# A change to a kernel

A Trainium2 kernel in raw Bass. Each change is traced through the code before it is run; then its result is given, and at the end why.

## The inputs

From the reference program:

~~~python
D_MODEL = 1024
BATCH = 1
SEQ = 256
DEPTH = 2
CHUNK = 64
NORM_EPS = 1e-6
A_HEAD_DIM = 64
A_WIDTH = D_MODEL // 2
A_HEADS = A_WIDTH // A_HEAD_DIM
A_DECAY_LORA = 64
A_ICLR_LORA = 64
A_VRES_LORA = 32
A_GATE_LORA = 128
A_GN_EPS = 64e-5
B_HEAD_DIM = 128
B_WIDTH = D_MODEL // 2
B_HEADS = B_WIDTH // B_HEAD_DIM
B_CONV = 4
EVEN_IN = 3 * A_WIDTH + 4 * B_WIDTH + 2 * B_HEADS
MIX_WIDTH = A_WIDTH + B_WIDTH
C_HEAD_DIM = 64
C_HEADS = D_MODEL // C_HEAD_DIM
C_WIDTH = C_HEADS * C_HEAD_DIM
C_WINDOW_CHUNKS = 8
C_MAX_REL = 256
D_FF = 4 * D_MODEL
PLE_DIM = 256
N_EVEN = (DEPTH + 1) // 2
N_ODD = DEPTH // 2
GRID_W = 64
CTX_LEN = 256
HEAD_DIM = 64
Q_BLOCK = 128
ROPE_THETA = 10000.0
EPS = 1e-6
MIX_HALF = D_MODEL // 2
NA_HEADS = MIX_HALF // HEAD_DIM
NA_WIN_R = 8
NA_WIN_C = 16
DA_VDIM = 2 * HEAD_DIM
DA_HEADS = MIX_HALF // DA_VDIM
GQA_Q_HEADS = MIX_HALF // HEAD_DIM
GQA_KV_HEADS = GQA_Q_HEADS // 4
HY_WIDTH = MIX_HALF
HY_EMB_DIM = 33
HY_FILTER_ORDER = 64
def setup_inputs(seed=0):
    out = dict(first_inputs(seed))
    for name, value in second_inputs(seed + 1).items():
        if name != "x":
            out[name + "_2"] = value
    return out
def setup_inputs(seed=0):
    import zlib
    import numpy as np
    out = dict(_drawn_inputs(seed))
    spreads = {}
    factors = {'rwkv_w1': 5.432,
     'rwkv_w2': 5.354,
     'rwkv_k_k': 3.618,
     'rwkv_ln_g': 2.963,
     'rwkv_ln_b': 6.437,
     'gdn_norm_g': 2.847,
     'attn_q_g': 8.0,
     'attn_k_g': 8.0,
     'ffn_conv_b_2': 8.0,
     'na_q_gain_2': 8.0,
     'na_k_gain_2': 8.0,
     'na_rpb_2': 200.0,
     'da_q_gain_2': 8.0,
     'da_k_gain_2': 8.0,
     'da_lambda_q1_2': 8.0,
     'da_lambda_k1_2': 6.979,
     'da_lambda_q2_2': 8.0,
     'da_lambda_k2_2': 8.0,
     'da_subln_gain_2': 6.721,
     'gqa_q_gain_2': 8.0,
     'gqa_k_gain_2': 8.0,
     'hy_conv_b_2': 5.446,
     'hy_freq_2': 8.0}
    for name, (base, spread) in spreads.items():
        noise = np.random.default_rng([zlib.crc32(name.encode()), seed]).standard_normal(out[name].shape)
        drawn = base * np.exp(spread * noise) if base else spread * noise
        out[name] = jnp.asarray(drawn.astype(out[name].dtype))
    for name, factor in factors.items():
        out[name] = (out[name] * factor).astype(out[name].dtype)
    return out
~~~

## The kernel

This version passes the check below. Parts that the changes do not touch are left out, as marked.

~~~python
from contextlib import ExitStack
import math
import numpy as np
import concourse.bass as bass
from concourse import mybir
ACT = mybir.ActivationFunctionType
ALU = mybir.AluOpType
AX = mybir.AxisListType
F32 = mybir.dt.float32
P = 128
D = 1024
KT = D // P
# ... lines 13 to 112 left out
def column_plan():
    at, out = 0, {}
    for name, n in (("mix0", 8), ("mix1", 8), ("ffn0", 8), ("ffn1", 8), ("mu_proj", 12), ("mu_keep", 12), ("mu_lora", 24),
                    ("w0", 4), ("a0", 4), ("k_k", 4), ("k_a", 4), ("r_k", 4), ("conv", 48), ("attn_q", 1), ("attn_k", 1),
                    ("c", 16), ("fconv_w0", 66), ("fconv_b0", 22), ("fconv_w1", 66), ("fconv_b1", 22),
                    ("na_q", 1), ("na_k", 1), ("da_q", 1), ("da_k", 1), ("lam", 4), ("subln", 1), ("gqa_q", 1), ("gqa_k", 1),
# ... lines 119 to 124 left out
    at, out = 0, {}
# ... lines 126 to 143 left out
    def one(self):
        self.n += self.by
        return self.by
    def wait_ge(self, sem, n):
        key = str(sem)
        if n > self.seen.get(key, 0):
            self.eng.wait_ge(sem, n)
            self.seen[key] = n
    def mark(self, *names):
        for name in names:
            self.marks[name] = (self.done, self.n)
def build(nc, T, out, counts):
    with ExitStack() as ctx:
# ... lines 157 to 160 left out
        tensor_done, scalar_done, vector_done = sem("tensor_done"), sem("scalar_done"), sem("vector_done")
# ... lines 162 to 183 left out
        arena = sb("arena", [P, AR])
# ... lines 185 to 208 left out
        SM = small
        block = ctx.enter_context(nc.Block())
        PLAN = weight_plan()
        WAT = {name: i for i, (name, _) in enumerate(PLAN)}
        SUMMED = {name for name, _ in PLAN if name.startswith(("down", "up", "cdown")) or name in ("qkv0", "qkv1", "qkv2", "qkv3","win3", "win4", "win0", "win1") or name.startswith("cup") and not name.endswith(".0")}
        def at(name):
            if name not in marks:
                unknown.add(name)
                return 0
            return marks[name][1]
# ... lines 219 to 232 left out
        def full(e, name):
            e.wait_ge(tensor_done, at(name))
            return PS[banks.get(name, 0)]
# ... lines 236 to 246 left out
        def pe_feature_block(wname, label, tok=SEQ, kt=KT, tiles=4, act_of=None, m0=0, col=None, after=None):
# ... lines 248 to 265 left out
        def pe_token_blocks(wnames, kts, label, lhs, tiles=2):
# ... lines 267 to 283 left out
        def pe_token_pair(names, label, lhs, ready={}, between={}):
# ... lines 285 to 301 left out
        def pe_tile_block(wname, label, banks_of, tiles, ready, between={}):
# ... lines 303 to 326 left out
        def pe_seven(label, chunks, lhs, SA, TB, ready, bank=None, between={}):
# ... lines 328 to 361 left out
        def dve_left_sums(label, n, a, S, bufs=2):
# ... lines 363 to 429 left out
        def pe_seven_rows(label, names, groups, S, T, act_of, n, seq=None, between={}):
# ... lines 431 to 438 left out
            for q, j in seq:
# ... lines 440 to 459 left out
                for i, m in enumerate(ms):
# ... lines 461 to 471 left out
        def dve_row_sums(label, q, names, cols, S, which, prev=None):
# ... lines 473 to 490 left out
        def dve_token_sums(label, h0, h1, T, parts=(0, 1, 2, 3)):
# ... lines 492 to 502 left out
        def act_seven_copy(label, q, j, dst):
            act.wait_ge(tensor_done, at(f"{label} p{q}.{j}"))
            activation(dst, PS[banks.get(f"{label} {'x' if j == 1 else 'z'}{q}", 0)][:, :], ACT.Copy).then_inc(scalar_done, act.one())
# ... lines 506 to 558 left out
        def pe_turn(label, srcs, b=None):
            ps = open_bank(label, b)
            for i, s in enumerate(srcs):
# ... lines 562 to 564 left out
        def copy_out(e, label, dst, src=None):
            ps = full(e, label)
            s = ps[:, :] if src is None else src(ps)
            if e is act:
                nc.scalar.activation(dst, s, ACT.Copy).then_inc(e.done, e.one())
# ... lines 570 to 573 left out
            if me != "pe":
                e.wait_ge(e.done, e.n)
            e.mark(f"{me} end {name}")
        tt = nc.vector.tensor_tensor
        ts = nc.vector.tensor_scalar
        stt = nc.vector.scalar_tensor_tensor
        activation = nc.scalar.activation
        SS = SM[:, 0:4]
        RS = SM[:, 4:8]
        def act_turn_all(label, tiles):
            for t in tiles:
                for h in range(2):
                    n = f"{label} turned {t}.{h}"
                    ps = full(act, n)
                    activation(HT[:, 4 * h:4 * h + 4, t * P:(t + 1) * P], ps[:, :].rearrange("p (k c) -> p k c", k=4), ACT.Copy).then_inc(scalar_done, act.one())
                    act.mark("read " + n)
                act.mark(f"{label} ready{t}")
        def dve_head_norm(label, src, sq, gains):
            dve.wait_ge(vector_done, dve.n)
            tt(sq, src, src, ALU.mult).then_inc(vector_done, dve.one())
            dve.wait_ge(vector_done, dve.n)
            dve.mark(label + " sq")
            dve.wait_ge(scalar_done, at(label + " root"))
            nc.vector.reciprocal(sq, sq).then_inc(vector_done, dve.one())
            dve.wait_ge(vector_done, dve.n)
            for a, b, g in gains:
                stt(src[:, a:b], src[:, a:b], g, sq[:, a:b], ALU.mult, ALU.mult).then_inc(vector_done, dve.one())
            dve.wait_ge(vector_done, dve.n)
            dve.mark(label + " normed")
        def pe_head_norm(label, sq, n, which="head_ones"):
            pe.wait_ge(vector_done, at(label + " sq"))
            for i in range(n):
                ps = open_bank(f"{label} ss{i}")
                mm(ps[:, :], K(which), sq[:, i * 512:(i + 1) * 512], True, True).then_inc(tensor_done, pe.one())
                pe.mark(f"{label} ss{i}")
        def act_head_norm(label, sq, n, scale, eps="eps"):
            for i in range(n):
                ps = full(act, f"{label} ss{i}")
                activation(sq[:, i * 512:(i + 1) * 512], ps[:, :], ACT.Sqrt, bias=K(eps), scale=scale).then_inc(scalar_done, act.one())
                act.mark(f"read {label} ss{i}")
            act.wait_ge(scalar_done, act.n)
            act.mark(label + " root")
        def pe_pairs(label, steps, PB, between={}):
            n = len(steps)
            for i in range(n + 3):
                if i < n:
                    u = steps[i]
                    ps = [open_bank(f"{label} s{i}.{s}", (2 * i + s) % 4) for s in range(2)]
                    last = [None, None]
                    for pair in zip(*u["scores"]):
                        for s, (a, b, q, k) in enumerate(pair):
                            last[s] = mm(ps[s][:, a:b], q, k, True, not u["table"])
                    for pair in zip(*u["table"]):
                        for s, (a, b, table) in enumerate(pair):
                            last[s] = mm(ps[s][:, a:b], K("ident"), table, False, True)
                    for s in range(2):
                        last[s].then_inc(tensor_done, pe.one())
                        pe.mark(f"{label} s{i}.{s}")
                    if i in between:
                        between[i]()
                if 2 <= i < n + 2:
                    j = i - 2
                    u = steps[j]
                    for s in range(1 if u["lam"] else 2):
                        pe.wait_ge(vector_done, at(f"{label} p{j}.{s}"))
                        ps = open_bank(f"{label} pt{j}.{s}", u["turn_bank"][s])
                        for c, a in enumerate(u["turn"]):
                            last = nc.tensor.transpose(ps[:, c * P:(c + 1) * P], PB[:, j % 3, s, a:a + P], K("ident"))
                        last.then_inc(tensor_done, pe.one())
                        pe.mark(f"{label} pt{j}.{s}")
                    pe.mark(f"{label} turned{j}")
                if i >= 3 and steps[i - 3]["pv"]:
                    j = i - 3
                    u = steps[j]
                    pe.wait_ge(scalar_done, at(f"{label} pt out{j}.0"))
                    if not u["lam"]:
                        pe.wait_ge(vector_done, at(f"{label} pt out{j}.1"))
                    ps = open_bank(f"{label} o{j}", u["out_bank"])
                    for r, m, a, b, l, x, first, stop in u["pv"]:
                        last = mm(ps[r:r + m, a:b], l, x, first, stop)
# ... lines 654 to 660 stand in the diff
                if i < n:
                    u, st = steps[i], pair_stats(i)
                    np_ = len(u["parts"])
                    if i >= 3:
                        act.wait_ge(tensor_done, at(f"{label} turned{i - 3}"))
                    for s in range(2):
                        ps = full(act, f"{label} s{i}.{s}")
                        act.wait_ge(vector_done, at(f"{label} max{i}.{s}"))
                        for p, (a, b) in enumerate(u["parts"]):
                            c = s * np_ + p
                            src, sign = (PB[:, i % 3, s, a:b], -1.0) if u["added"] else (ps[:, a:b], 1.0)
                            activation(PB[:, i % 3, s, a:b], src, ACT.Exp, bias=st[:, c:c + 1], scale=sign,
                                       accum_out=st[:, 4 + c:5 + c]).then_inc(scalar_done, act.one())
                        act.mark(f"{label} e{i}.{s}")
                        if not u["added"]:
                            act.mark(f"read {label} s{i}.{s}")
                    if i in between:
                        between[i]()
                if 2 <= i < n + 2:
                    j = i - 2
                    u = steps[j]
                    if u["free"] is not None:
                        act.wait_ge(tensor_done, at(f"{label} o{u['free']}"))
                    copy_out(act, f"{label} pt{j}.0", u["pt"][0], u["view"])
                    act.mark(f"{label} pt out{j}.0")
# ... lines 686 to 694 stand in the diff
                    for s in range(2):
                        ps = full(dve, f"{label} s{i}.{s}")
                        if u["added"]:
                            if i >= 3:
                                dve.wait_ge(tensor_done, at(f"{label} turned{i - 3}"))
                            for p, ((a, b), table) in enumerate(zip(u["parts"], u["added"][s])):
                                c = s * np_ + p
                                nc.vector.tensor_tensor_reduce(PB[:, i % 3, s, a:b], ps[:, a:b], table, -1.0, 3e38, ALU.add, ALU.min,
                                                               st[:, c:c + 1]).then_inc(vector_done, dve.one())
                            dve.mark(f"read {label} s{i}.{s}")
                        else:
                            w = u["parts"][-1][1]
                            nc.vector.tensor_reduce(st[:, s * np_:(s + 1) * np_], ps[:, 0:w].rearrange("p (a c) -> p a c", a=np_), AX.X,
                                                    ALU.max, negate=True).then_inc(vector_done, dve.one())
                        dve.mark(f"{label} max{i}.{s}")
                if 1 <= i < n + 1:
                    j = i - 1
                    u, st = steps[j], pair_stats(j)
                    np_ = len(u["parts"])
                    dve.wait_ge(scalar_done, at(f"{label} e{j}.1"))
                    nc.vector.reciprocal(st[:, 8:8 + 2 * np_], st[:, 4:4 + 2 * np_]).then_inc(vector_done, dve.one())
                    dve.wait_ge(vector_done, dve.n)
                    if u["lam"]:
                        stt(st[:, 12:12 + np_], st[:, 4:4 + np_], lam, st[:, 8 + np_:8 + 2 * np_], ALU.mult, ALU.mult).then_inc(vector_done, dve.one())
                        dve.wait_ge(vector_done, dve.n)
                        for p, (a, b) in enumerate(u["parts"]):
                            stt(PB[:, j % 3, 0, a:b], PB[:, j % 3, 1, a:b], st[:, 12 + p:13 + p], PB[:, j % 3, 0, a:b],
                                ALU.mult, ALU.add).then_inc(vector_done, dve.one())
                        dve.mark(f"{label} p{j}.0")
                    else:
                        for s in range(2):
                            for p, (a, b) in enumerate(u["parts"]):
                                c = 8 + s * np_ + p
                                ts(PB[:, j % 3, s, a:b], PB[:, j % 3, s, a:b], st[:, c:c + 1], None, ALU.mult).then_inc(vector_done, dve.one())
                            dve.mark(f"{label} p{j}.{s}")
                if 2 <= i < n + 2 and not steps[i - 2]["lam"]:
                    j = i - 2
                    u = steps[j]
                    if u["free"] is not None:
                        dve.wait_ge(tensor_done, at(f"{label} o{u['free']}"))
                    copy_out(dve, f"{label} pt{j}.1", u["pt"][1], u["view"])
# ... lines 736 to 747 stand in the diff
                                                       sums[:, col:col + 1]).then_inc(vector_done, dve.one())
        ar = Arena()
        R, KF, VF, AV, KK, WI, WN, TMP = (ar.take(4, SEQ) for _ in range(8))
        YA, GA, YB = (ar.take(2, 512) for _ in range(3))
        base1 = ar.at
        VT, AT_, BT, KTM = (ar.take(2, 512) for _ in range(4))
        MRB, MRK = ar.take(16, P), ar.take(16, P)
        LT1, XI1, XT1 = ar.take(16, P), ar.take(16, P), ar.take(16, P)
        T1 = ar.take(6, 4, P)
        def flat(ap):
            return ap.rearrange("p a b -> p (a b)")
        def k4(ap):
            return ap.rearrange("p (k c) -> p k c", k=4)
        def two(ap):
            return ap.rearrange("p (a c) -> p a c", a=2)
        XN1 = arena[:, base1:base1 + 2 * D].rearrange("p (a b) -> p a b", a=2)
        JK0 = flat(MRB).rearrange("p (a b) -> p a b", a=2)
        WMU = flat(MRB).rearrange("p (k c) -> p k c", k=KT)
        YS, LH = two(flat(MRK)[:, 0:512]), two(flat(MRK)[:, 512:1024])
        SQK, INVK = flat(MRK)[:, 1024:2048].rearrange("p (g c) -> p g c", g=4), flat(MRB)[:, 0:SEQ]
        VN1 = YA.rearrange("p t c -> p (t c)").rearrange("p (g c) -> p g c", g=4)
        LVT = flat(WN).rearrange("p (t c) -> p t c", t=2)
        LAK = T1[:, 0:4, :, :].rearrange("p a c d -> p (a c) d")
        YA4 = flat(YA).rearrange("p (a c d) -> p a c d", a=2, c=4)
        MASKED1 = [T1[:, 0], T1[:, 1], YA4[:, 0], YA4[:, 1]]
        LX1 = [T1[:, 2 + g] for g in range(4)]
        PU = T1[:, 0:2].rearrange("p a c d -> p a (c d)")
        APT = TMP
        SAs, ST = flat(LT1)[:, 0:512], flat(LT1)[:, 512:768]
        SQ1 = flat(LT1)[:, 1024:2048].rearrange("p (t c) -> p t c", t=2)
        BON = SM[:, 16:32]
        LNG, LNB, NG = HT[:, 0:2, 0:SEQ], HT[:, 2:4, 0:SEQ], HT[:, 4, 0:P]
        def w8(ap):
            return flat(ap).rearrange("p (a c) -> p a c", a=8)
        CVQK, CVV = HT[:, :, SEQ:2 * SEQ], X[:, 2, :]
        GB = two(X[:, 3, :])
        SQ2 = arena[:, 1024:3072].rearrange("p (a c) -> p a c", a=8)
        INVG = flat(AV)[:, 0:512]
        DT, EG, QK, LT2 = w8(KF), w8(VF), w8(AV), w8(KK)
        GW, BW, BB = w8(YB), w8(KK), w8(YB)
        KTQ = HT[:, 4:8, SEQ:2 * SEQ]
        XI2, XT2 = XI1[:, 0:8, :], XI1[:, 8:16, :]
        MASKED2, LX2 = [T1[:, 2], T1[:, 3]], [T1[:, 4], T1[:, 5]]
        KBP, KD, QD, WT = w8(WN), w8(AT_), XT1[:, 0:8, :], XT1[:, 8:16, :]
        UB = flat(KF).rearrange("p (t c) -> p t c", t=2)
        SB_, VNb = flat(KK)[:, 0:512].rearrange("p (h c) -> p h c", h=4), flat(KK)[:, 512:1024]
        ALr, DTr = SM[:, 64:68], SM[:, 68:72]
        BETA, GTt, GC = SM[:, 72:80], SM[:, 80:88], SM[:, 88:96]
        BEG, KDS, ZZ, ZN = SM[:, 96:104], SM[:, 104:112], SM[:, 112:120], SM[:, 120:128]
        INV2 = SM[:, 128:136]
        def cv(m):
            return CVQK[:, m, :] if m < 8 else CVV[:, (m - 8) * SEQ:(m - 7) * SEQ]
        def b3(ap):
            return ap.rearrange("p (t h) -> p t h", t=2)
        def slot8(t, hd):
            return t * 8 + (hd % 2) * 4 + hd // 2
        def heads_of(ap, half):
            return ap.rearrange("p (g h c) -> p h g c", h=2, c=64)[:, half]
        def pe_inverse_first(label, groups, XT):
            for g in range(groups):
                pe.wait_ge(vector_done, at(f"{label} 1.{g} X"))
                pe_turn(f"{label} first{g}", [XT[:, 4 * g + i, :] for i in range(4)])
        def pe_lx(label, k, g, masked, XI):
            lab = f"{label} {k}.{g}"
            pe.wait_ge(vector_done, at(lab + " masked"))
            if k == 1:
                pe.wait_ge(scalar_done, at(f"read {label} first{g}"))
            else:
                pe.wait_ge(vector_done, at(lab + " X"))
            ps = open_bank(lab + " LX")
            for i in range(4):
                last = mm(ps[:, i * P:(i + 1) * P], masked[g][:, i, :], XI[:, 4 * g + i, :], True, True)
            last.then_inc(tensor_done, pe.one())
            pe.mark(lab + " LX")
        def pe_xlx(label, k, g, lx, XT):
            lab = f"{label} {k}.{g}"
            pe.wait_ge(scalar_done, at(f"read {lab} LX"))
            if k > 1:
                pe.wait_ge(vector_done, at(f"{lab} XT"))
            if k < 5:
                ps = open_bank(lab + " XLX")
# ... lines 829 to 887 left out
        def dve_mod(i):
# ... lines 889 to 894 left out
            for m in (1, 4):
                c = MOD[:, i, 8 * m:8 * m + 8, :]
                ts(c, c, 1.0, None, ALU.add).then_inc(vector_done, dve.one())
# ... lines 898 to 1009 left out
        def pe_chunk_in(c):
# ... lines 1011 to 1013 left out
            for g in range(4):
                for j, Q in enumerate((APT, R)):
# ... lines 1016 to 1199 left out
        def act_keep(n, i, dst, h):
            ps = full(act, f"raw {n}.{h}")
            for j in range(2):
                m = 2 * h + j
                activation(dst[:, m, :], ps[:, j * SEQ:(j + 1) * SEQ], ACT.Identity, scale=C("mu_keep", 4 * i + m)).then_inc(scalar_done, act.one())
            act.mark(f"kept {n}.{h}")
        def act_bq(j):
            ps = full(act, f"bq.{j}")
            for i in range(2):
                m = 2 * j + i
                activation(cv(m), ps[:, i * SEQ:(i + 1) * SEQ], ACT.Identity, scale=C("conv", 36 + m)).then_inc(scalar_done, act.one())
            act.mark(f"bq kept{j}")
        def act_mix():
# ... lines 1213 to 1244 left out
            activation(WN, WI, ACT.Exp, scale=e).then_inc(scalar_done, act.one())
            activation(KK, KK, ACT.Exp, scale=-e).then_inc(scalar_done, act.one())
            act.wait_ge(scalar_done, act.n)
            activation(WI, WI, ACT.Exp, scale=-e).then_inc(scalar_done, act.one())
# ... lines 1249 to 1266 left out
            for k in range(1, 6):
# ... lines 1268 to 1279 left out
                if k == 4:
# ... lines 1281 to 1290 left out
                    activation(b3(ZZ), p3[:, :, 4:8], ACT.Copy).then_inc(scalar_done, act.one())
# ... lines 1292 to 1324 left out
            activation(SM[:, 48:64], SM[:, 32:48], ACT.Sqrt, bias=K("gn_eps"), scale=1.0 / 64).then_inc(scalar_done, act.one())
# ... lines 1326 to 1382 left out
        def dve_y_centre():
            dve.wait_ge(vector_done, dve.n)
            nc.vector.tensor_reduce(SM[:, 32:48], Y16, AX.X, ALU.add).then_inc(vector_done, dve.one())
            dve.wait_ge(vector_done, dve.n)
            ts(SM[:, 32:48], SM[:, 32:48], 1.0 / 64, None, ALU.mult).then_inc(vector_done, dve.one())
            dve.wait_ge(vector_done, dve.n)
            tt(Y16, Y16, bc(SM[:, 32:48], [P, 16, 64]), ALU.subtract).then_inc(vector_done, dve.one())
            dve.wait_ge(vector_done, dve.n)
        def dve_y_var():
            tt(Q16, Y16, Y16, ALU.mult).then_inc(vector_done, dve.one())
            dve.wait_ge(vector_done, dve.n)
            nc.vector.tensor_reduce(SM[:, 32:48], Q16, AX.X, ALU.add).then_inc(vector_done, dve.one())
            dve.wait_ge(vector_done, dve.n)
            dve.mark("y var")
        def dve_y_scale():
            dve.wait_ge(scalar_done, at("y root"))
            nc.vector.reciprocal(SM[:, 48:64], SM[:, 48:64]).then_inc(vector_done, dve.one())
            dve.wait_ge(vector_done, dve.n)
            tt(Y16, Y16, bc(SM[:, 48:64], [P, 16, 64]), ALU.mult).then_inc(vector_done, dve.one())
# ... lines 1402 to 1438 left out
        def dve_mix():
            w = ring[:, WAT["lora_in"] % RING, 0:2048].rearrange("p (k c) -> p k c", k=KT)
            dve.wait_ge(slot_loaded[WAT["lora_in"] % RING], 16 * (WAT["lora_in"] // RING + 1))
            for i, (a, b) in enumerate(((0, 64), (64, 128), (128, 256))):
# ... lines 1443 to 1453 left out
            for g in range(4):
                ts(VN1[:, g, :], KF[:, g, :], C("k_k", g), None, ALU.mult).then_inc(vector_done, dve.one())
# ... lines 1456 to 1469 left out
            for g in range(4):
                ts(TMP[:, g, :], AV[:, g, :], 1.0, C("k_a", g), ALU.subtract, ALU.mult).then_inc(vector_done, dve.one())
# ... lines 1472 to 1560 left out
            for t in range(2):
                ps = full(dve, f"gcb{t}")
                for h in range(4):
                    ts(DT[:, 4 * t + h, :], ps[:, h * P:(h + 1) * P], GC[:, 4 * t + h:4 * t + h + 1], 0.0,
# ... lines 1565 to 1671 left out
        def act_norm_root(label, inv):
            ps = full(act, f"{label} ss")
            activation(inv, ps[:, :], ACT.Sqrt, bias=K("eps"), scale=1.0 / 64).then_inc(scalar_done, act.one())
# ... lines 1675 to 1694 left out
        def pe_rotate(label, tiles):
            for b in range(0, len(tiles), 2):
                ps = open_bank(f"rot {label}{b // 2}")
                for j, q in enumerate(tiles[b:b + 2]):
# ... lines 1699 to 1711 left out
        def keep_and_square(label, dst, sq, view=None):
            ps = full(act, label)
            s = ps[:, :] if view is None else view(ps)
            activation(dst, s, ACT.Copy).then_inc(scalar_done, act.one())
            activation(sq, s, ACT.Square).then_inc(scalar_done, act.one())
            act.mark("read " + label)
        def dve_add(label, h, tiles, gate=None):
# ... lines 1719 to 1738 left out
        def act_start():
            act.wait_ge(vector_done, at("ada zero"))
            activation(SM[:, 254:255], SCW[:, 0, 0:1], ACT.Sqrt).then_inc(scalar_done, act.one())
# ... lines 1742 to 1748 left out
        def dve_start():
# ... lines 1750 to 1758 left out
            for n in ("attn_q", "na_q", "da_q", "gqa_q"):
                ts(C(n), C(n), 0.125, None, ALU.mult).then_inc(vector_done, dve.one())
            ts(C("mu_keep", 0, 12), C("mu_keep", 0, 12), -1.0, 1.0, ALU.mult, ALU.add).then_inc(vector_done, dve.one())
            dve.mark("kept ready")
            ts(C("subln"), C("subln"), 1.0 - (0.8 - 0.6), None, ALU.mult).then_inc(vector_done, dve.one())
        def act_eout():
            for h in range(2):
                if h == 1:
                    act.wait_ge(vector_done, at("ob sq"))
                    activation(INV2, INV2, ACT.Sqrt, bias=K("eps"), scale=1.0 / P).then_inc(scalar_done, act.one())
                    act.mark("ob root")
                for t in range(2):
                    n = f"ymix turned {t}.{h}"
                    ps = full(act, n)
                    activation(HT[:, 4 * h:4 * h + 4, t * P:(t + 1) * P], k4(ps[:, :]), ACT.Copy).then_inc(scalar_done, act.one())
# ... lines 1774 to 1776 left out
        def pe_eout():
            ws, pss = [], {}
            for h, (Y, src) in enumerate(((YA, "ya src"), (YB, "yb src"))):
# ... lines 1780 to 1857 left out
        def act_mlp(i):
# ... lines 1859 to 1885 left out
            activation(RS[:, 0:2], SS[:, 0:2], ACT.Sqrt, bias=K("eps"), scale=1.0 / D).then_inc(scalar_done, act.one())
# ... lines 1887 to 1899 left out
        def dve_mlp(i):
# ... lines 1901 to 1944 left out
            for n, (names, kt) in enumerate(down_chunks(i)):
# ... lines 1946 to 1982 left out
        for g in range(8):
            u = {"scores": [], "added": [], "table": [], "parts": [(0, 256), (256, 384)], "turn": (256, 0, 128),
                 "turn_bank": [4 + (2 * g + s) % 3 for s in range(2)], "out_bank": 7, "lam": False,
# ... lines 1986 to 2038 left out
        def act_attn():
            act_rms("mix1", 1, four(JK3[:, 1, :]))
            for n, Q, sq in (("q", QB, SQ3), ("k", KB, SQK3)):
# ... lines 2042 to 2047 left out
                activation(Q[:, 0:4, 0:P], k4(ps[:, :]), ACT.Copy).then_inc(scalar_done, act.one())
# ... lines 2049 to 2121 left out
        def dve_gate(i, s, j, before=None):
# ... lines 2123 to 2189 left out
        def act_rms(label, t, junk):
# ... lines 2191 to 2194 left out
            activation(RS[:, t:t + 1], SS[:, t:t + 1], ACT.Sqrt, bias=K("eps"), scale=1.0 / D).then_inc(scalar_done, act.one())
            act.mark(f"{label} rms{t}")
        def dve_unit(label, t, dst):
# ... lines 2198 to 2200 left out
            ts(dst, four(X[:, t, :]), RS[:, t:t + 1], None, ALU.mult).then_inc(vector_done, dve.one())
            dve.mark(f"{label} xn {t}")
        def dve_turned(label, t, scale, shift=None, parts=(0, 1)):
            for h in parts:
# ... lines 2205 to 2207 left out
                tt(dst, k4(ps[:, :]), bc(scale(t)[:, 4 * h:4 * h + 4], [P, 4, P]), ALU.mult).then_inc(vector_done, dve.one())
# ... lines 2209 to 2214 left out
        def act_turned(label, t, scale, shift, parts=(1,)):
            for h in parts:
                n = f"{label} turned {t}.{h}"
                ps = full(act, n)
                for k in range(4 * h, 4 * h + 4):
                    activation(HT[:, k, t * P:(t + 1) * P], ps[:, (k - 4 * h) * P:(k - 4 * h + 1) * P], ACT.Identity, bias=shift(t)[:, k:k + 1],
                               scale=scale(t)[:, k:k + 1]).then_inc(scalar_done, act.one())
# ... lines 2222 to 2243 left out
        def act_ffn(i, S):
# ... lines 2245 to 2257 left out
            for m in range(2):
                ps = full(act, f"gup{i}.{m}")
                activation(cup_raw(i, m)[:, :, 0, 1:1 + SEQ], ps[:, 0:S * SEQ].rearrange("p (s c) -> p s c", s=S), ACT.Copy).then_inc(scalar_done, act.one())
# ... lines 2261 to 2265 left out
            for p in range(5):
                l = f"cup{i} {p}"
                for q in range(len(cup_groups[i])):
# ... lines 2269 to 2278 left out
                    activation(cup_block(i, 0, 0), cup_view(i)(ps[:, :]), ACT.Copy).then_inc(scalar_done, act.one())
                    act.mark(f"read {l} x{q}", f"{l} first{q}")
                    todo = [(m, j) for j, m in enumerate(cup_outputs(i, p, q))]
# ... lines 2282 to 2292 left out
        def dve_ffn(i, S):
# ... lines 2294 to 2313 left out
            def conv(m, j):
                c, raw = cup_cv(i, j), cup_raw(i, j)[:, :, 0, :]
                ts(c, raw[:, :, 0:SEQ], C(f"fconv_w{i}", m), None, ALU.mult).then_inc(vector_done, dve.one())
# ... lines 2317 to 2343 left out
            for g, (p, q) in enumerate(groups()):
# ... lines 2345 to 2355 left out
                ms = list(enumerate(cup_outputs(i, p, q)))
# ... lines 2357 to 2364 left out
            for s in range(S):
                l = f"cdown{i}.{s}"
                for n, (names, kt) in enumerate(cdown_chunks(i, s)):
# ... lines 2368 to 2384 left out
        LAMR = SM[:, 136:144]
# ... lines 2386 to 2404 left out
        for g in range(4):
            pt = PTN[g % 2]
            for c in range(3):
                u = {"parts": [(0, 512)] if c < 2 else [(0, 256), (256, 512)], "added": [], "table": [[], []], "lam": False,
# ... lines 2409 to 2427 left out
        for g in range(4):
            for c in range(3):
                i = len(even_steps)
                pt = PTN[0][:, 0, i % 2, :]
                u = {"parts": [(0, 512)] if c < 2 else [(0, 256), (256, 512)], "added": [], "table": [], "lam": True,
# ... lines 2433 to 2448 left out
        def pe_even():
# ... lines 2450 to 2484 left out
            ps = open_bank("lam")
            pe.wait_ge(vector_done, at("lam in"))
            mm(ps[:, 0:2], K("ones"), LAMR[:, 0:2], True, True).then_inc(tensor_done, pe.one())
            pe.mark("lam")
# ... lines 2489 to 2538 left out
        def act_even():
# ... lines 2540 to 2547 left out
            def first(p, q):
                l = f"win {p}"
                ps = full(act, f"{l} x{q}")
                activation((QN if p else QD5)[:, 2 * q:2 * q + 2, SEQ:512], two(ps[:, :]), ACT.Copy).then_inc(scalar_done, act.one())
# ... lines 2552 to 2582 left out
            ps = full(act, "lam")
            activation(LAMR[:, 2:4], ps[:, 0:2], ACT.Exp).then_inc(scalar_done, act.one())
            act.wait_ge(scalar_done, act.n)
            act.mark("read lam", "lam exp")
# ... lines 2587 to 2595 left out
            ss = SM[:, 152:168]
            activation(ss, ss, ACT.Sqrt, bias=K("eps"), scale=1.0 / P).then_inc(scalar_done, act.one())
            act.mark("subln root")
            for t in range(4):
                n = f"yd turned {t}"
                ps = full(act, n)
                activation(KN[:, :, t * P:(t + 1) * P], k4(ps[:, :]), ACT.Identity, scale=C("subln")).then_inc(scalar_done, act.one())
                act.mark("read " + n)
        def dve_even():
# ... lines 2605 to 2640 left out
            tt(LAMR[:, 0:2], C("lam", 0, 2), C("lam", 2, 2), ALU.mult).then_inc(vector_done, dve.one())
            dve.mark("lam in")
# ... lines 2643 to 2662 left out
            dve.wait_ge(scalar_done, at("lam exp"))
            tt(LAMR[:, 4:5], LAMR[:, 3:4], LAMR[:, 2:3], ALU.subtract).then_inc(vector_done, dve.one())
            dve.wait_ge(vector_done, dve.n)
            ts(LAMR[:, 4:5], LAMR[:, 4:5], -(0.8 - 0.6), None, ALU.add).then_inc(vector_done, dve.one())
            dve.wait_ge(vector_done, dve.n)
            dve_pairs("even", even_steps, PB5, LAMR[:, 4:5], SM[:, 152:168], junk512)
            dve.mark("subln sums")
            dve.wait_ge(scalar_done, at("subln root"))
            nc.vector.reciprocal(SM[:, 152:168], SM[:, 152:168]).then_inc(vector_done, dve.one())
            dve.wait_ge(vector_done, dve.n)
            y = YD.rearrange("p t (h c) -> p t h c", h=4)
            for t in range(4):
                tt(y[:, t], y[:, t], bc(SM[:, 152 + 4 * t:156 + 4 * t], [P, 4, P]), ALU.mult).then_inc(vector_done, dve.one())
# ... lines 2676 to 2704 left out
        for g in range(4):
            pt = PT7[g % 2]
            for t in range(2):
                u = {"scores": [], "parts": [(0, 512)], "added": [], "table": [], "lam": False, "turn": (0, P, 2 * P, 3 * P),
# ... lines 2709 to 2825 left out
        def act_odd():
            for t in (2, 3):
                act_rms("mod o", t, four(JK7[:, t % 2, :]))
            def hu_out(*banks_):
                for j in banks_:
                    ps = full(act, f"hu.{j}")
                    for i in range(2):
                        g = 2 * j + i
                        activation(UC[:, g, :], ps[:, i * SEQ:(i + 1) * SEQ], ACT.Identity, bias=C("hconv_b", g),
                                   scale=C("hconv_w", 12 + g)).then_inc(scalar_done, act.one())
# ... lines 2836 to 2865 left out
        def copy_out2(e, label, dst, m):
            ps = full(e, label)
            nc.scalar.activation(dst, ps[0:m, :], ACT.Copy).then_inc(e.done, e.one())
# ... lines 2869 to 2872 left out
        def dve_odd():
# ... lines 2874 to 2878 left out
            def angle(j):
                ps = full(dve, f"filter mm{j}")
                ts(h, ps[0:64, 0:SEQ], C("hb", j)[0:64, :], C("hfreq")[0:64, :], ALU.add, ALU.mult).then_inc(vector_done, dve.one())
                dve.wait_ge(vector_done, dve.n)
                dve.mark(f"read filter mm{j}")
                ts(tmp, h, 1.0 / (2 * math.pi), ROUND, ALU.mult, ALU.add).then_inc(vector_done, dve.one())
                dve.wait_ge(vector_done, dve.n)
                ts(tmp, tmp, ROUND, None, ALU.subtract).then_inc(vector_done, dve.one())
# ... lines 2887 to 2891 left out
                ts(h, h, 3.1415925, -3.1415925, ALU.min, ALU.max).then_inc(vector_done, dve.one())
# ... lines 2893 to 2975 left out
        def _(sp):
# ... lines 2977 to 2986 left out
            for i, (name, cols) in enumerate(PLAN):
# ... lines 2988 to 3076 left out
def lay_out(a):
# ... lines 3078 to 3084 left out
    def cols(prefix, w, at=0):
# ... lines 3086 to 3128 left out
    for i, (name, n) in enumerate(plan):
        assert blocks[name].shape[1] == n, (name, blocks[name].shape, n)
        W[i, :, :n] = blocks[name]
    def col(v):
# ... lines 3133 to 3139 left out
    lam = [f[f"da_lambda_{n}_2"][0] for n in ("q1", "q2", "k1", "k2")]
    cp = {"mix0": col(f["norm_mix_g"][0]), "mix1": col(f["norm_mix_g"][1]), "ffn0": col(f["norm_ffn_g"][0]),
          "ffn1": col(f["norm_ffn_g"][1]), "mu_proj": col(f["rwkv_mu_proj"][0]), "mu_keep": col(f["rwkv_mu_proj"][0]), "mu_lora": col(f["rwkv_mu_lora"][0]),
          "w0": col(f["rwkv_w0"][0]), "a0": col(f["rwkv_a0"][0]), "k_k": col(f["rwkv_k_k"][0]), "k_a": col(f["rwkv_k_a"][0]),
          "r_k": col(f["rwkv_r_k"][0]), "conv": col(f["gdn_conv_w"][0]), "attn_q": twice(f["attn_q_g"][0])[:, None],
          "attn_k": twice(f["attn_k_g"][0])[:, None],
          "c": np.stack([col(f["c_2"][0]), col(f["c_ctx_2"])], 2).reshape(P, 16),
          "fconv_w0": col(f["ffn_conv_w_2"][0]), "fconv_b0": col(f["ffn_conv_b_2"][0]), "fconv_w1": col(f["ffn_conv_w_2"][1]),
          "fconv_b1": col(f["ffn_conv_b_2"][1]), "na_q": twice(f["na_q_gain_2"][0])[:, None], "na_k": twice(f["na_k_gain_2"][0])[:, None],
          "da_q": twice(f["da_q_gain_2"][0])[:, None], "da_k": twice(f["da_k_gain_2"][0])[:, None],
          "lam": np.concatenate([pad(v) for v in lam], 1), "subln": f["da_subln_gain_2"][0][:, None], "gqa_q": twice(f["gqa_q_gain_2"][0])[:, None],
          "gqa_k": twice(f["gqa_k_gain_2"][0])[:, None], "hconv_w": col(f["hy_conv_w_2"][0]), "hconv_b": col(f["hy_conv_b_2"][0]),
          "hb": np.concatenate([pad(f[f"hy_b{j}_2"][0]) for j in (1, 2, 3)], 1), "hfreq": pad(f["hy_freq_2"][0]), "hskip": col(f["hy_skip_2"][0]),
          "bada0": col(f["b_ada_2"][0]), "bada1": col(f["b_ada_2"][1])}
    colp = np.zeros((P, NCOL), np.float32)
    for name, (at, n) in CPLAN.items():
# ... lines 3156 to 3181 left out
~~~

## The check

Each version is built for the chip and then run in the instruction-level simulator with its race detector on. The run must end, and the outputs must be finite and agree with the reference within bounds. A version can fail by a data race, a semaphore race, a deadlock, NaN or inf, wrong values, a read of memory that it has not written, or a refusal by the build. The simulator fills memory that was never written with NaN and refuses most reads of bytes that still belong to an earlier tile.

## Change 1, to the kernel above

~~~diff
--- before.py
+++ after.py
@@ -654,7 +654,7 @@
                     last.then_inc(tensor_done, pe.one())
                     pe.mark(f"{label} o{j}")
         def pair_stats(i):
-            return SM[:, 168 + 16 * (i % 4):184 + 16 * (i % 4)]
+            return SM[:, 168 + 16 * (i % 5):184 + 16 * (i % 5)]
         def act_pairs(label, steps, PB, between={}):
             n = len(steps)
             for i in range(n + 3):
@@ -686,9 +686,15 @@
                 if i >= 3 and steps[i - 3]["pv"] and not steps[i - 3]["lam"]:
                     u = steps[i - 3]
                     copy_out(act, f"{label} o{i - 3}", u["out"], lambda ps: ps[:, 0:u["out"].shape[-1]])
+                if i >= 3 and steps[i - 3]["lam"]:
+                    u, st = steps[i - 3], pair_stats(i - 3)
+                    ps = full(act, f"{label} o{i - 3}")
+                    for p, (o, col) in enumerate(u["out"]):
+                        activation(o, ps[:, p * P:(p + 1) * P], ACT.Copy, scale=st[:, 8 + p:9 + p]).then_inc(scalar_done, act.one())
+                    act.mark(f"read {label} o{i - 3}")
         def dve_pairs(label, steps, PB, lam=None, sums=None, junk=None, between={}):
             n = len(steps)
-            for i in range(n + 3):
+            for i in range(n + 4):
                 if i < n:
                     u, st = steps[i], pair_stats(i)
                     np_ = len(u["parts"])
@@ -736,12 +742,9 @@
                     dve.mark(f"{label} pt out{j}.1")
                 if i in between:
                     between[i]()
-                if i >= 3 and steps[i - 3]["lam"]:
-                    u, st = steps[i - 3], pair_stats(i - 3)
-                    ps = full(dve, f"{label} o{i - 3}")
-                    for p, (o, col) in enumerate(u["out"]):
-                        ts(o, ps[:, p * P:(p + 1) * P], st[:, 8 + p:9 + p], None, ALU.mult).then_inc(vector_done, dve.one())
-                    dve.mark(f"read {label} o{i - 3}")
+                if i >= 4 and steps[i - 4]["lam"]:
+                    u = steps[i - 4]
+                    dve.wait_ge(scalar_done, at(f"read {label} o{i - 4}"))
                     dve.wait_ge(vector_done, dve.n)
                     for p, (o, col) in enumerate(u["out"]):
                         nc.vector.tensor_tensor_reduce(junk[:, p * P:(p + 1) * P], o, o, 1.0, 0.0, ALU.mult, ALU.add,
~~~

### Trace

1. Hunks in order.
 - `pair_stats`: modulus 4 becomes 5. The slots were SM columns 168:232; slot 4 adds 232:248.
 - `act_pairs`: for steps with `lam`, ACT at trip i reads the PSUM bank of `o{i-3}`, scales by `st[:, 8+p]`, writes `o`, increments scalar_done and marks `read {label} o{i-3}`.
 - `dve_pairs` range: n+3 trips become n+4.
 - `dve_pairs` tail: the `ts` scaling out of PSUM, its `full(dve, ...)` and its mark go. At i >= 4 there is a wait on scalar_done, then the existing wait on vector_done, then the square-sum of `o` into `sums`.

2. Width of the new slot. Trip i=4 gives SM[:, 232:248]. `act_start` writes SM[:, 254:255], so the tensor has at least 255 columns and 248 fits. Does another name live in 232:248? The printed names are SS 0:4, RS 4:8, BON 16:32, the 32:64 statistics, 64:136 through INV2, LAMR 136:144, and sums 152:168. The dummy at 254 is outside the slot. None overlaps. A user in left-out lines cannot be judged.

3. Layout within a slot. With two parts, maxima take 0:4, sums 4:8, reciprocals 8:12, and lam products 12:14. ACT reads 8+p, the reciprocal of stream 0's sum for part p, exactly the column that the removed `ts` read. The `stt` combination leaves exp0 + lam*sum0/sum1*exp1, so multiplying by 1/sum0 afterwards is still the right scaling. The value is unchanged.

4. Is the reciprocal visible to ACT at trip j+3? ACT adds no direct vector_done wait for it. The chain is:
 - DVE at trip j+1 issues `nc.vector.reciprocal(st[:, 8:...])` and waits on its own count. It then issues the `stt`s and marks `p{j}.0`.
 - PE waits `vector_done, at(p{j}.0)` before the transposes.
 - ACT copies `pt{j}.0` after the tensor wait and marks `pt out{j}.0`.
 - PE waits scalar_done for that mark before the `o{j}` matmuls.
 - ACT's `full(act, o{j})` waits tensor_done at `o{j}`.
 Every link is a semaphore on the producing instruction, so the read follows completion.

5. Slot reuse. ACT now reads slot j%5 at its trip j+3, and DVE overwrites that slot with the maxima of step j+5 at trip j+5. What holds DVE back? At DVE trip j+4 the new block executes `dve.wait_ge(scalar_done, at(read o{j}))`. For j=12, ACT reads slot 2 at trip 15, DVE waits at trip 16, and DVE writes step 17 (slot 2) at trip 17. With modulus 4, step 16 would have written the slot at trip 16, before the tail wait of that trip. With five slots that write comes after the tail wait. ACT's exp accumulator writes of step j+5 follow `max{j+5}`.

6. Mixed steps. `even_steps` holds 12 steps with lam False, then 12 with lam True, so n=24. Step 11 is not lam, so its `o` still goes through `copy_out(act, ...)` at i=14. Step 12 uses the new block at ACT i=15 and the DVE tail at i=16. The last step, 23, is ACT i=26 (n+3=27 trips, indices 0 to 26) and DVE i=27 (28 trips, indices 0 to 27). No step is lost.

7. The extra DVE trip. At i=n+3 the guards `i < n`, `1 <= i < n+1` and `2 <= i < n+2` are false, and `steps[i-4]` is steps[n-1], in range. `if i in between` could fire only for a key n+3; the dictionaries are left out. For lists with no lam the trip does nothing else. The next call reuses slot 0 only after the last read was waited for.

8. Read of `o` by DVE. ACT writes all parts, then marks its count. DVE waits that count, and `tensor_tensor_reduce` reads `o` twice from SBUF, as before. The kept `dve.wait_ge(vector_done, dve.n)` orders the writes to `junk`. Later, `subln sums` is marked after trip 27, and the in-place `tt` on YD runs on DVE after all those waits. Both scaling and normalisation therefore see finished data.

9. Earlier users of the `o` bytes. The writer moved from DVE to ACT, so old DVE accesses need an order. The chain of step 4 passes through `p{j}.0`, a later vector_done count than all DVE work before that trip's scaling, and the tensor wait covers earlier PE work up to `o{j}`.

10. PSUM bank release. The mark name is unchanged, but its semaphore is now scalar_done. `mark` stores `(self.done, self.n)`, and read marks already come from both ACT and DVE, for example `read {label} s{i}.{s}`. The body of `open_bank` is left out; existing `o` banks of non-lam steps are already released by ACT. If PE reopens one output bank at trip j+4, it needs ACT's trip j+3, issued earlier.

11. Could the waits form a cycle? Middle trip i=18:
 - DVE's tail waits ACT's `read o14`, from ACT trip 17.
 - That ACT read waits PE `o14` (PE trip 17), after `pt15`, which needs `p15.0` from DVE trip 16, and `pt out14.0` from ACT trip 16.
 - ACT trip 17 needs `max17` from DVE trip 17, ahead of the tail of trip 18.
 All edges go to earlier trips or earlier places. On ACT, the `pt{i-2}.0` copy precedes the wait for `o{i-3}`, and PE issues in that same order, so the inner trip closes too.

12. Operand rules. ACT may read fp32 PSUM and write SBUF, and the Trainium skill's ScalarE page allows scale as a [128,1] per-partition pointer; st[:, 8+p:9+p] is that shape. Printed lines pair pointer scales with `ACT.Identity`, and this one uses `ACT.Copy`. The same page says a plain copy runs there, and the tables page names operand handling for Copy without forbidding a pointer scale. A small risk remains. Copy needs no different table set.

13. Weighing: no printed line yields a fault. The riskiest new access is ACT's late read of `st[:, 8+p]` against DVE's reuse of the slot; the modulus 5 together with `dve.wait_ge(scalar_done, at(f"{label} read..."))`, written in the code as `at(f"read {label} o{i - 4}")`, closes it. Residual doubts are an unseen user of columns 232:248 and the Copy scale form. The forecast is that the version passes.

Verdict before the run: it passes the check (chance of passing: 85 in 100).

### Result

The version passed the check. It also gave the right result on a Trainium2 chip.

## Why change 1 passed

A near version failed with a data race:

~~~text
RaceCondition: Single-core race (core 0)
WRITE(arena) without proper synchronization with prior op WRITE(arena) which is DVE instruction #979, but this WRITE is only synchronized with DVE instructions through #976.
Prior Instruction I-10167 : DVE TENSOR_TENSOR_REDUCE wait:S[scalar_done]>=434 out=[dt.float32@arena_set+4096:[[28672, 128], [1, 128]], dt.float32@small_set+162:[[256, 128], [1, 1]]] in=[dt.float32@arena_set+22784:[[28672, 128], [1, 128]], dt.float32@arena_set+22784:[[28672, 128], [1, 128]], 0, 1] isa_opcode=174 verify=True op_name=TENSOR_TENSOR_REDUCE rd1_en=True subdim=0 shape=CustomDveShape.TTSS imm2=0.0 row=2 perf_max=0 stateful=False 
[cut]
~~~

From that version to this one:

~~~diff
--- before.py
+++ after.py
@@ -746,4 +746,5 @@
                     u = steps[i - 4]
                     dve.wait_ge(scalar_done, at(f"read {label} o{i - 4}"))
+                    dve.wait_ge(vector_done, dve.n)
                     for p, (o, col) in enumerate(u["out"]):
                         nc.vector.tensor_tensor_reduce(junk[:, p * P:(p + 1) * P], o, o, 1.0, 0.0, ALU.mult, ALU.add,
~~~

The easy place to break is the DVE tail that keeps only the square-sums. `nc.vector.tensor_tensor_reduce(junk[:, p * P:(p + 1) * P], o, o, ...)` writes the same `junk` columns on every lam trip. The line `dve.wait_ge(vector_done, dve.n)` in front of that loop orders each trip's write after the previous one. While `1 <= i < n + 1`, the wait after `nc.vector.reciprocal` already does so; in the closing trips that block is skipped, and only this line is left.

The near version lacks exactly that line. Its message names a WRITE(arena) against the earlier TENSOR_TENSOR_REDUCE, DVE #979, with the later write synchronized only through #976. That instruction reads one arena range twice and writes arena and small column 162, inside `SM[:, 152:168]`, so it is an earlier square-sum with its write to `junk`. The later instruction is cut off, but adding the one wait before the square-sums removes the race. The wait on `read {label} o{i - 4}` proves ACT's count, not the completion of the latest DVE writes.

The rule comes from the message: the checker wants proper synchronization between overlapping DVE writes, here this wait. Whether the missing wait would go wrong on a chip is not run.

The moved scaling holds too. ACT's read of `st` comes after the reciprocal through `p{j}.0`, the transposes, `pt out{j}.0` and `o{j}`. Slot `j % 5` is next written at DVE trip j+5, after the wait of trip j+4 on ACT's read.

The trace in hindsight. The forecast was right. Step 8 decides it: it names the kept vector_done wait as what orders `junk`, which the near version confirms. Step 13 ranked the statistics slot as riskiest; step 5 had closed that with correct numbers.

Step 9 is false: "a later vector_done count than all DVE work before that trip's scaling". `p{j}.0` is marked at DVE trip j+1, while the old scaling of step j stood at trip j+3, so DVE work of trips j+2 and j+3 comes after that count.

Steps 6 and 2 rested on left-out lines: the 12 plus 12 steps of `even_steps`, and the users of columns 232:248. The pass settles that columns 232:248 did no harm and that `ACT.Copy` accepts a pointer scale, in both simulator and chip run.

To carry over. When one engine's write is moved to another engine and its consumer stays behind, check that the consumer's own scratch writes, such as `junk`, still have a same-engine completion wait or an explicit drain where, as here, the wait on the new producer does not supply it.
